# A change to a kernel

A Trainium2 kernel in raw Bass. Each change is traced through the code before it is run; then its result is given, and at the end why.

## The inputs

From the reference program:

~~~python
D_MODEL = 2048
BATCH = 1
SEQ = 256
DEPTH = 2
EXPAND = 2
D_INNER = EXPAND * D_MODEL
PLE_DIM = 256
N_MIXERS = 2
POOL_WINDOWS = (2, 4, 8, 16)
N_POOL_GROUPS = len(POOL_WINDOWS)
POOL_GROUP_DIM = D_INNER // N_POOL_GROUPS
LRU_HEADS = 16
LRU_BLOCK = D_INNER // LRU_HEADS
CONV_WIDTH = 4
LRU_C = 8.0
RMS_EPS = 1e-6
N_POOL_LAYERS = (DEPTH + 1) // 2
N_LRU_LAYERS = DEPTH // 2
MLA_HEADS = 8
MLA_NOPE = 128
MLA_ROPE = 64
MLA_QK = MLA_NOPE + MLA_ROPE
MLA_V = 128
MLA_Q_RANK = 512
MLA_KV_RANK = 512
MLA_WIDTH = MLA_HEADS * MLA_V
ROPE_THETA = 10000.0
Q_BLOCK = 128
SGU_GROUPS = 8
SGU_CHUNK = 128
SGU_WIDTH = 1024
SGU_GROUP_DIM = SGU_WIDTH // SGU_GROUPS
GLA_HEADS = 4
GLA_DK = 128
GLA_DV = 256
GLA_GATE_RANK = 16
GLA_TAU = 16.0
GLA_CHUNK = 128
GLA_WIDTH = GLA_HEADS * GLA_DV
N_BRANCH = 3
BRANCH_WIDTH = 1024
EPS = 1e-6
IN_COLS = sum(IN_SIZES)
IN_SPLITS = tuple(int(c) for c in np.cumsum(IN_SIZES)[:-1])
_drawn_inputs = setup_inputs
def setup_inputs(seed=0):
    out = dict(first_inputs(seed))
    for name, value in second_inputs(seed + 1).items():
        if name != "x":
            out[name + "_2"] = value
    return out
def setup_inputs(seed=0):
    import zlib
    import numpy as np
    out = dict(_drawn_inputs(seed))
    spreads = {}
    factors = {'conv_b': 3.203,
     'lru_ba': 8.0,
     'lru_bx': 8.0,
     'g_ple_in': 3.72,
     'norm_g_2': 8.0,
     'mla_cq_norm_2': 8.0,
     'mla_ckv_norm_2': 8.0,
     'mla_w_uq_2': 3.654,
     'mla_q_norm_2': 8.0,
     'mla_k_norm_2': 8.0,
     'sgu_v_norm_2': 8.0,
     'sgu_b_s_2': 8.0,
     'gla_w_a2_2': 5.455,
     'gla_b_a_2': 8.0,
     'gla_o_norm_2': 8.0}
    for name, (base, spread) in spreads.items():
        noise = np.random.default_rng([zlib.crc32(name.encode()), seed]).standard_normal(out[name].shape)
        drawn = base * np.exp(spread * noise) if base else spread * noise
        out[name] = __import__('jax').numpy.asarray(drawn.astype(out[name].dtype))
    for name, factor in factors.items():
        out[name] = (out[name] * factor).astype(out[name].dtype)
    return out
~~~

## The kernel

This version passes the check below. Parts that the changes do not touch are left out, as marked.

~~~python
from contextlib import ExitStack
import numpy as np
import concourse.bass as bass
from concourse import mybir
P = 128
HALF = P // 2
T = 256
D = 2048
DI = 4096
ND = D // P
NI = DI // P
PLE = 256
NP_ = PLE // P
UNIT_TILES = 8
UNIT = UNIT_TILES * P
SLOTS = 4
LOOKAHEAD = SLOTS - 1
BANKS = 4
FED = ("window", "gate", "conv", "gqk")
CHUNKS = ((0, 1), (1, 2), (2, 4), (4, 8), (8, 12), (12, 16))
MIX_ORDER = (2, 1, 0)
LRU_BANKS = 6
ALL_BANKS = 7
EPS = 1e-6
POOL_WINDOWS = (2, 4, 8, 16)
PAD = 16
TAPS = 4
HEADS = 16
A_HEADS, NOPE, ROPE, RANK = 8, 128, 64, 512
QK = NOPE + ROPE
G_HEADS, G_DK, G_TAU, LEVELS = 4, 128, 16.0, 8
S_GROUPS = 8
NEG = -1.0e30
GELU_A, GELU_C = 0.7978845608028654, 0.044715
TWO_PI = (6.28125, 0.0019353071693331003, 1.0253131677018246e-11)
LRU_C = 8.0
F32 = mybir.dt.float32
F32R = mybir.dt.float32r
ALU = mybir.AluOpType
ACT = mybir.ActivationFunctionType
class Product:
    def __init__(self, depth, operand):
        self.depth, self.operand = depth, operand
class Stage:
    def __init__(self, name, products, turns, readers):
# ... lines 46 to 59 left out
        self.by_rows = self.fed
    def bank(self, i, j):
        if self.by_rows and i == 0 and j < 3:
            return BANKS + j
        return (self.bank0 + j) % self.n_banks
    def last_unit(self, i, j):
        return self.units - 1 if self.by_rows and i == 0 else self.products[j].last_unit
    def marks_to(self, tile):
        return sum(m <= tile for m in self.marks)
class Chain:
    def __init__(self, sem):
        self.sem, self.steps = sem, 0
    def link(self, eng, ins):
        ins.then_inc(self.sem, 1)
        self.steps += 1
        eng.wait_ge(self.sem, self.steps)
class Side:
    def __init__(self, *works):
        self.works = [[w, next(w, None)] for w in works]
    def run(self, now):
        for w in self.works:
            while w[1] is not None and w[1] <= now:
                w[1] = next(w[0], None)
    def finished(self):
        return all(w[1] is None for w in self.works)
def wait(eng, sem, value):
    if value > 0:
        eng.wait_ge(sem, value)
CHANNELS = (
# ... lines 89 to 100 left out
N_CHANNELS = _at
TABLES = [("ident", P), ("masks", (LEVELS - 1) * HALF), ("tri", P), ("neg", P), ("sel", 4), ("rep1", P),
# ... lines 103 to 107 left out
N_TABLES = _at
def build(nc, weights, x_in, p_in, channels, inv_counts, tables, positions, w_a2, w_s, b_s, x_scratch,
          out):
    with ExitStack() as ctx:
        def sb(name, shape, dt=F32, into=ctx):
            return into.enter_context(nc.sbuf_tensor(name, shape, dt))
        def sem(name):
            return ctx.enter_context(nc.semaphore(name))
# ... lines 116 to 127 left out
        rms = sb("rms", [P, T])
        mean_d = sb("mean_d", [P, P])
        power = sb("power", [P, 5])
        ones_col, eps_col, eps4_col, eps128_col = (power[:, 2:3], power[:, 3:4], power[:, 1:2],
# ... lines 132 to 144 left out
        def place(name, at, shape, dt=F32):
            with ExitStack() as over:
                if at:
                    sb(f"under_{name}", [P, int(at * 256)], F32, over)
                return sb(name, shape, dt, over)[:]
# ... lines 150 to 184 left out
        banks = ctx.enter_context(nc.psum_tensor("banks", [P, BANKS, 2 * T], F32))
        ms_bank = ctx.enter_context(nc.psum_tensor("ms_bank", [P, 2 * T], F32))
        pm = ctx.enter_context(nc.psum_tensor("pm", [P, 3, 2 * T], F32))
# ... lines 188 to 196 left out
        x_updated, x_hi, x_sq, xs_ready = sem("x_updated"), sem("x_hi"), sem("x_sq"), sem("xs_ready")
        ms_ready, root_ready, rstd_ready = (sem("ms_ready"),
                                                      sem("root_ready"), sem("rstd_ready"))
        sq_used, sq_last, sq_summed, scaled = sem("sq_used"), sem("sq_last"), sem("sq_summed"), sem("scaled")
        lru_root, lru_p, lru_at, lru_m, lru_b, lru_y = (
# ... lines 202 to 225 left out
        def col(name, m, n=1):
            c = COLUMN[name]
            return chan[:, c + m:c + m + n]
        from_xs = lambda turn, k: xs[:, k, :]
        from_inner = lambda turn, k: inner[:, k, :]
        stages = []
        def stage(name, products, turns, signals, count=None, readers=None):
            s = Stage(name, products, turns, readers or "D" * len(products))
            s.layer = layer
            s.counts = {}
            s.signals, s.count = signals, count or turns * len(products)
            s.n_banks = {"lru": LRU_BANKS, "plain": ALL_BANKS}.get(name, BANKS)
            s.by_rows = s.fed or name == "squared" and layer == 1
            stages.append(s)
        for layer in range(2):
# ... lines 241 to 245 left out
            else:
                stage("conv", [Product(ND, from_xs) for _ in range(4)], NI // 4, "q p")
                lru = []
                for h in range(4):
                    lru += [Product(2, lambda turn, k, h=h: inner[:, turn * 8 + 2 * h + k, :])
                            for _ in range(4)] + [Product(ND, from_xs) for _ in range(2)]
                stage("lru", lru, HEADS // 4, "t q p", count=NI,
                      readers="AAAADD" * 4)
            stage("squared", [Product(NI, from_inner) for _ in range(4)], ND // 4, "p", readers="AAAA")
            stage("plain", [Product(NP_, lambda turn, k: xs[:, ND - NP_ + k, :]) for _ in range(16)], 1, "",
                  readers="AAAD" * 4)
            stage("gate", [Product(ND, from_xs) for _ in range(4)], ND // 4, "t q p")
# ... lines 258 to 279 left out
        COUNTED = {"t": act_ready, "q": res_ready, "p": pool_done}
# ... lines 281 to 283 left out
        for s in stages:
            bank0 = 0 if s.name in ("lru", "plain") else bank0
            s.unit0, s.bank0, s.base = unit0, bank0, dict(base)
            s.mark0, s.read0 = mark0, dict(read0)
# ... lines 288 to 290 left out
            for e in read0:
                read0[e] += s.turns * s.readers.count(e)
            for c in s.signals.split():
                base[c] += s.counts.get(c, s.count)
            s.end = dict(base)
        n_units = unit0
        assert n_units == weights.shape[0], (n_units, weights.shape)
        norms = {}
        for l in range(2):
            for which in ("enter", "out", "ple", "gate"):
                norms[l, which] = len(norms)
        for l in (2, 3):
            for which in ["enter", "cq", "ckv"] + [f"gla{h}" for h in range(G_HEADS)]:
                norms[l, which] = len(norms)
        ends = {(s.layer, s.name): s.end for s in stages}
        named = {(s.layer, s.name): s for s in stages}
        def at_unit(s, i, u):
            return s.unit0 + i * s.units + u - named[s.layer, "latent"].unit0
        def at_end(s, i, j):
            return at_unit(s, i, s.last_unit(i, j))
        def scored_at(n):
            return 4 + 6 * n
        block = ctx.enter_context(nc.Block())
        def used(s, i, u):
            return i * len(s.marks) + (s.mark0 + s.marks_to((u + 1) * UNIT_TILES))
        def used_before(s, i, u):
            if u:
                return used(s, i, u - 1)
            return used(s, i - 1, s.units - 1) if i else s.mark0
        def product_end(s, i, j):
            p = s.products[j]
            if s.by_rows and i == 0:
                return s.mark0 + len(s.marks)
            return i * len(s.marks) + (s.mark0 + s.marks_to(p.first_tile + p.depth))
        READ = {"D": dve_read, "A": act_read}
        def read_of(s, i, j):
            e = s.readers[j]
            return READ[e], i * s.readers.count(e) + (s.read0[e] + s.readers[:j + 1].count(e))
        def read_end(s):
            return read_of(s, s.turns - 1, s.width - 1)
        def product_bank(s, i, j):
            b = s.bank(i, j)
            return banks[:, b, 0:T] if b < BANKS else pm[:, b - BANKS, 0:T]
        def occupant(s, i, j):
            n, b = stages.index(s), s.bank(i, j)
            while True:
                j -= 1
                if j < 0:
                    i, j = i - 1, s.width - 1
                if i < 0:
# ... lines 341 to 344 left out
                    i, j = s.turns - 1, s.width - 1
                if s.bank(i, j) == b:
                    return s, i, j
        def events(s, i, u):
            if s.by_rows and i == 0:
                return [(0, 0)] if u == s.units - 1 else []
            if s.by_rows and i == 1 and u < 3:
                return [(0, u + 1)]
            if s.fed and i == 1 and u < 5:
                return [(1, u - 3)]
            return [(i, j) for j, p in enumerate(s.products)
                    if p.last_unit == u and not (s.fed and i == 1 and j < 2)]
        def before(s, i, j):
            return (i, j - 1) if j else (i - 1, s.width - 1)
        @block.sync
        def _(sp):
            def load(n, slot):
                if n >= n_units:
                    return
                wait(sp, lo_done, n - SLOTS + 1)
                sp.dma_start(raw[:, slot, :], weights[n]).then_inc(raw_in[slot], 16)
# ... lines 366 to 369 left out
            def store(i, j0, j1):
                s = stages[-1]
                sp.wait_ge(*read_of(s, i, j1 - 1))
                m = slice(i * 4 + j0, i * 4 + j1)
                sp.dma_start(out[:, m, :], x_buf[:, m, :]).then_inc(out_done, 16)
            for s in stages:
                def turn(i):
                    for u in range(s.units):
                        load(i * s.units + (s.unit0 + u + LOOKAHEAD),
                             (s.unit0 + u + LOOKAHEAD) % SLOTS)
# ... lines 380 to 387 left out
        def _(pe):
            def products(s, i, ready, after, side):
                tile = 0
                for j, p in enumerate(s.products):
                    bank = product_bank(s, i, j)
                    held = occupant(s, i, j)
                    if held is not None:
                        pe.wait_ge(*read_of(*held))
                    k = 0
                    while k < p.depth:
                        u, c = divmod(p.first_tile + k, UNIT_TILES)
                        n = min(p.depth - k, UNIT_TILES - c)
                        slot = (s.unit0 + u) % SLOTS
                        unit = i * s.units + (s.unit0 + u + 1)
                        if c == 0:
                            pe.wait_ge(hi_done, unit)
                        for t in range(n):
                            if ready is not None:
                                ready(j, k + t)
                            w = slice((c + t) * P, (c + t + 1) * P)
                            x = p.operand(i, k + t)
                            nc.tensor.matmul(bank, w_hi[:, slot, w], x[:, 0:T], start=(k + t == 0), stop=False)
                            nc.tensor.matmul(bank, w_hi[:, slot, w], x[:, T:2 * T], start=False, stop=False)
                        if c == 0:
                            if side is not None:
                                side.run(at_unit(s, i, u) - 1)
                            pe.wait_ge(lo_done, unit)
                        for t in range(n):
                            w = slice((c + t) * P, (c + t + 1) * P)
                            ins = nc.tensor.matmul(bank, w_lo[:, slot, w], p.operand(i, k + t)[:, 0:T],
                                                   start=False, stop=(k + t == p.depth - 1))
                        ins.then_inc(pe_mark, 1)
                        k += n
                    if after is not None and j == after[0]:
                        after[1]()
            def mean_square(l, which, source):
                wait(pe, root_ready, norms[l, which])
                for j, a in enumerate(source):
                    ins = nc.tensor.matmul(ms_bank[:, 0:T], mean_d[:, :], a,
                                           start=(j == 0), stop=(j == len(source) - 1))
                ins.then_inc(ms_ready, 1)
            def square_block(l, which, f, b):
                pe.wait_ge(x_sq, f * 4 + b + 1)
                if b == 0:
                    wait(pe, root_ready, norms[l, which])
                for j in range(4):
                    ins = nc.tensor.matmul(ms_bank[:, 0:T], mean_d[:, :], (act if b % 2 else val)[:, j, :],
                                           start=(b == j == 0), stop=(b == j == 3))
                ins.then_inc(ms_ready if b == 3 else sq_used, 1)
            def first_turn(s, operand, ready, after_unit):
                for j in range(4):
                    held = occupant(s, 0, j)
                    if held is not None:
                        pe.wait_ge(*read_of(*held))
                for u in range(s.units):
                    slot = (s.unit0 + u) % SLOTS
                    tile_of = [divmod(u * UNIT_TILES + c, 4) for c in range(UNIT_TILES)]
                    pe.wait_ge(hi_done, s.unit0 + u + 1)
                    for c, (k, j) in enumerate(tile_of):
                        if j == 0:
                            ready(k)
                        bank, w = product_bank(s, 0, j), slice(c * P, (c + 1) * P)
                        nc.tensor.matmul(bank, w_hi[:, slot, w], operand[:, k, 0:T], start=(k == 0), stop=False)
                        nc.tensor.matmul(bank, w_hi[:, slot, w], operand[:, k, T:2 * T], start=False, stop=False)
                    pe.wait_ge(lo_done, s.unit0 + u + 1)
                    for c, (k, j) in enumerate(tile_of):
                        bank, w = product_bank(s, 0, j), slice(c * P, (c + 1) * P)
                        ins = nc.tensor.matmul(bank, w_lo[:, slot, w], operand[:, k, 0:T], start=False,
                                               stop=(k == s.products[0].depth - 1))
                    ins.then_inc(pe_mark, 1)
                    after_unit(u)
            def fed_turn(s, f, which):
                def squares_between(u):
                    if f < 5 and u in (2, 4, 6):
                        square_block(s.layer, which, f, u // 2 - 1)
                first_turn(s, xs, lambda k: pe.wait_ge(xs_ready, f * ND + k + 1), squares_between)
                if f < 5:
                    square_block(s.layer, which, f, 3)
                else:
                    pe.wait_ge(sq_summed, 1)
                    mean_square(s.layer, which, [sq_sum[:, j, :] for j in range(4)])
            def turn_tiles(c, use, r, source):
                wait(pe, turn_read, (c * 3 + use) * 4 + r - 1)
                for t in range(4):
                    ins = nc.tensor.transpose(pm[:, r % 2, t * P:(t + 1) * P],
                                              source[:, t, (r // 2) * P:(r // 2 + 1) * P],
                                              tab[:, TABLE["ident"]])
                ins.then_inc(turned, 1)
            def latent_norms(c):
                yield 16
                pe.wait_ge(pool_done, ends[c + 2, "latent"]["p"])
                mean_square(c + 2, "cq", [acc[:, :]])
                yield 18
                mean_square(c + 2, "ckv", [acc_kv[:, :]])
            def gla_scored(c, n):
                h, half = divmod(n, 2)
                N = c * 2 * G_HEADS + n
                pe.wait_ge(gla_q, N + 1)
                pe.wait_ge(gla_k, N + 1)
                if n < 2:
                    pe.wait_ge(turn_read, c * 12 + 4)
                else:
                    pe.wait_ge(gla_scores_read, N - 1)
                for t in range(3 if half else 4):
                    m = 1 << (4 * half + t)
                    for chunk in range(2):
                        span = slice(chunk * P, (chunk + 1) * P)
                        second_half = g_q[:, t, span].rearrange("p (n b m) -> p n b m", b=2, m=m)[:, :, 1, :]
                        ins = nc.tensor.matmul(pm[:, half, t * P + chunk * HALF:t * P + (chunk + 1) * HALF],
                                               g_d[n % 2][:, t, span], second_half, start=True, stop=True)
                if half:
                    nc.tensor.matmul(pm[:, 1, 3 * P:4 * P], g_d[n % 2][:, 3, 0:P], g_q[:, 3, P:2 * P],
                                     start=True, stop=True)
                    wait(pe, gla_normed, c * G_HEADS + h)
                    for chunk in range(2):
                        span = slice(chunk * P, (chunk + 1) * P)
                        ins = nc.tensor.matmul(pm[:, 2, span], gqk[:, 4 + h, span], gqk[:, h, span],
                                               start=True, stop=True)
                ins.then_inc(gla_scores, 1)
            def gla_output(c, h):
                pe.wait_ge(gla_scores_read, c * 2 * G_HEADS + 2 * h + 2)
                for j in range(2):
                    v0, v1 = (g_v[:, b, h * T + j * P:h * T + (j + 1) * P] for b in range(2))
                    nc.tensor.matmul(pm[:, 2, j * T:j * T + P], v0, g_a[:, 0, :], start=True, stop=True)
                    nc.tensor.matmul(pm[:, 2, j * T + P:(j + 1) * T], v1, g_a[:, 1, :], start=True,
                                     stop=False)
                    ins = nc.tensor.matmul(pm[:, 2, j * T + P:(j + 1) * T], v0, g_a[:, 2, :],
                                           start=False, stop=True)
                ins.then_inc(gla_out, 1)
            def gla(c):
# ... lines 518 to 522 left out
                for h in range(G_HEADS):
                    ins = nc.tensor.matmul(pm[:, h // 2, (h % 2) * T:(h % 2 + 1) * T],
                                           wa2[:, h * P:(h + 1) * P], ka, start=True, stop=True)
                ins.then_inc(gla_logit, 1)
                for r in range(4):
# ... lines 528 to 535 left out
            def gla_results(c):
                for h in range(G_HEADS):
                    yield scored_at(2 * h + 2) - 2
                    gla_output(c, h)
                    yield max(scored_at(2 * h + 2), 20)
                    pe.wait_ge(gla_sq, c * G_HEADS + h + 1)
                    mean_square(c + 2, f"gla{h}", [g_sq[:, 0, :], g_sq[:, 1, :]])
            def spatial_gate(c):
# ... lines 544 to 546 left out
                for tb in range(2):
                    ins = nc.tensor.matmul(pm[:, 0, tb:tb + 1], acc[:, tb * P:(tb + 1) * P],
                                           mean_d[:, 0:1], start=(tb == 0), stop=(tb == 1),
                                           skip_group_check=True)
                ins.then_inc(sgu_ms, 1)
                for r in range(4):
# ... lines 553 to 556 left out
                for g in range(S_GROUPS):
# ... lines 558 to 564 left out
                    for chunk in range(2):
                        ins = nc.tensor.matmul(pm[:, g % 2, chunk * P:(chunk + 1) * P],
                                               s_vt[:, chunk, g * P:(g + 1) * P], w_st[:, g, :],
                                               start=True, stop=True)
                    ins.then_inc(sgu_mix, 1)
            def attention_sums(c, r):
                pe.wait_ge(att_qsq, 4 * c + r + 1)
                half = r % 2
                for tb in range(2):
# ... lines 574 to 577 left out
                    nc.tensor.matmul(pm[:, 2, at:at + 4], rope_sq, rows, start=(r == tb == 0),
                                     stop=False, skip_group_check=True)
                    for h in range(4):
                        ins = nc.tensor.matmul(pm[:, 2, at + h:at + h + 1], q_sq[:, h, tok],
                                               ones_col, start=False,
                                               stop=(r == 3 and tb == 1 and h == 3),
                                               skip_group_check=True)
                ins.then_inc(att_qms, 1)
            def attention_spread(c, r):
                pe.wait_ge(att_diag, 2 * c + r + 1)
                if r == 0:
                    pe.wait_ge(turn_read, c * 12 + 12)
                else:
                    pe.wait_ge(att_krstd, 4 * c + 2)
                for b in range(8):
                    at = (b % 2) * T + (b // 4) * P
                    ins = nc.tensor.matmul(pm[:, (b % 4) // 2, at:at + P], mean_d[:, :], diag[:, b, :],
                                           start=True, stop=True)
                ins.then_inc(att_spread, 1)
            def attention_scores(c, h):
# ... lines 598 to 604 left out
                for tb in range(2):
                    keys = slice(0, (tb + 1) * P)
                    o_ = pm[:, 0, 0:P] if tb == 0 else pm[:, 0, P:3 * P]
                    tok = slice(tb * P, (tb + 1) * P)
                    nc.tensor.matmul(o_, q_buf[:, h, tok], k_buf[:, h, keys], start=True, stop=False)
                    nc.tensor.matmul(o_, q_rope[:, 0, tok], kr[:, 0, keys], start=False, stop=False)
                    ins = nc.tensor.matmul(o_, q_rope[:, 1, tok], kr[:, 1, keys], start=False, stop=True)
                ins.then_inc(att_scores, 1)
            def attention_turn(c, h):
                g = c * A_HEADS + h
                pe.wait_ge(att_probs, g + 1)
                wait(pe, att_pt, g)
                for t in range(3):
                    ins = nc.tensor.transpose(pm[:, 1, t * P:(t + 1) * P],
                                              probs[h % 2][:, t * P:(t + 1) * P],
                                              tab[:, TABLE["ident"]])
                ins.then_inc(att_turned, 1)
            def attention_output(c, h):
                g = c * A_HEADS + h
                pe.wait_ge(att_pt, g + 1)
                wait(pe, att_done, g)
                v0, v1 = (a_v[:, b, h * P:(h + 1) * P] for b in range(2))
                nc.tensor.matmul(pm[:, 2, 0:P], v0, probs_t[:, 0:P], start=True, stop=True)
                nc.tensor.matmul(pm[:, 2, P:T], v0, probs_t[:, P:2 * P], start=True, stop=False)
                nc.tensor.matmul(pm[:, 2, P:T], v1, probs_t[:, 2 * P:3 * P], start=False, stop=True)\
                    .then_inc(att_o, 1)
            def attention(c):
# ... lines 632 to 638 left out
                pe.wait_ge(sgu_read, (c + 1) * S_GROUPS)
                nc.tensor.matmul(pm[:, 0, 0:T], tab[:, TABLE["rep1"]], ka, start=True, stop=True)
                nc.tensor.matmul(pm[:, 0, T:2 * T], tab[:, TABLE["rep2"]], ka, start=True, stop=True)\
                    .then_inc(att_rep, 1)
                for r in range(4):
# ... lines 644 to 655 left out
                    if h >= 2:
                        attention_output(c, h - 2)
                    if 1 <= h <= A_HEADS:
                        yield 80 + 3 * h
                        attention_turn(c, h - 1)
            side = None
            pe.wait_ge(consts_ready, 1)
            feeds = 0
            for n, s in enumerate(stages):
                l = s.layer
                ready = after = None
                if s.fed:
                    if l == 3:
                        pe.wait_ge(att_done, A_HEADS)
                    fed_turn(s, feeds, "ple" if s.name == "gate" else "enter")
                    feeds += 1
                elif s.name in ("squared", "wo"):
                    def ready(j, k, b=stages[n - 1].base["p"]):
                        if j == 0:
                            pe.wait_ge(pool_done, b + k + 1)
                    if s.by_rows:
                        first_turn(s, inner, lambda k: ready(0, k), lambda u: None)
                elif s.name == "plain":
                    def ready(j, k):
                        if j == 0:
                            pe.wait_ge(p_ready, l * NP_ + k + 1)
                    def out_square():
                        pe.wait_ge(pool_done, s.base["p"])
                        mean_square(l, "out", [acc[:, :]])
                    after = (3, out_square)
                elif s.name == "mix":
                    def ready(j, k):
                        if j in (1, 3, 5) and k == 0:
                            pe.wait_ge(pool_done, ends[l, ("zc", "zb", "za")[j // 2]]["p"])
                elif s.name == "gv":
                    side = Side(latent_norms(l - 2), gla(l - 2), gla_results(l - 2), spatial_gate(l - 2),
                                attention(l - 2))
                if s.name in ("uq", "ukv"):
                    pe.wait_ge(res_ready, ends[l, "latent"]["q"])
                for i in range(1 if s.by_rows else 0, s.turns):
                    if s.name == "pooled":
                        pe.wait_ge(tile_split, i * 8 + 8)
                    elif s.name == "lru":
                        pe.wait_ge(pool_done, stages[n - 1].base["p"] + i * 8 + 8)
                    products(s, i, None if i else ready, after, side)
                if s.name == "gate":
                    pe.wait_ge(pool_done, s.end["p"])
                    pe.wait_ge(sq_last, l + 1)
                    mean_square(l, "gate", [acc[:, :], val[:, 0, :]])
                if s.name == "mix":
                    assert side.finished()
                    side = None
        @block.scalar
        def _(sc):
            def split_hi(n, slot, free):
                if n >= n_units:
                    return
                sc.wait_ge(raw_in[slot], (n - slot) * 4 + 16)
                wait(sc, pe_mark, free)
                nc.scalar.activation(w_hi[:, slot, :], raw[:, slot, :], ACT.Copy).then_inc(hi_done, 1)
            def hi_tiles(f, gain, chunk):
                k0, k1 = CHUNKS[chunk]
                if f == 0:
                    sc.wait_ge(x_first[k0 // 4], 16)
                elif f == 5:
                    sc.wait_ge(*read_of(named[2, "wo"], k0 // 4, 3))
                else:
                    sc.wait_ge(x_updated, (f - 1) * len(CHUNKS) + chunk + 1)
                for k in range(k0, k1):
                    nc.scalar.activation(xs[:, k, 0:T], x_buf[:, k, :], ACT.Copy, scale=col(gain, k))\
                        .then_inc(x_hi, 1)
            def squares(f, b):
                if b >= 2:
                    sc.wait_ge(sq_used, f * 3 + b - 1)
                nc.scalar.activation((act if b % 2 else val)[:, :, :], x_buf[:, 4 * b:4 * b + 4, :], ACT.Square)\
                    .then_inc(x_sq, 1)
            def fed_turn(s, f, gain):
                def split(u):
                    n_ = s.unit0 + u + LOOKAHEAD
                    split_hi(n_, n_ % SLOTS, used_before(s, 0, u))
                if f < 5:
                    if s.name != "gate":
                        hi_tiles(f, gain, 0)
                        hi_tiles(f, gain, 1)
                        hi_tiles(f, gain, 2)
                    if f == 0:
                        split_hi(1, 1, 0)
                        split_hi(2, 2, 0)
                    squares(f, 0)
                    hi_tiles(f, gain, 3)
                    split(0)
                    squares(f, 1)
                    split(1)
                    hi_tiles(f, gain, 4)
                    split(2)
# ... lines 751 to 761 left out
            def root(l, which, width=D, eps=eps_col):
                q = norms[l, which]
                sc.wait_ge(ms_ready, q + 1)
                wait(sc, rstd_ready, q)
                nc.scalar.activation(rms[:], ms_bank[:, 0:T], ACT.Sqrt, scale=D / width,
                                     bias=eps).then_inc(root_ready, 1)
            def rope_tables():
                sc.wait_ge(rope_arg, 1)
                nc.scalar.activation(rope_sin[:], sq[:], ACT.Sin).then_inc(rope_done, 1)
                nc.scalar.activation(rope_cos[:], acc_kv[:], ACT.Sin).then_inc(rope_done, 1)
            def read_turned(c, use, r, dest, scale=None):
                sc.wait_ge(turned, (c * 3 + use) * 4 + r + 1)
                d = dest[:, r // 2, (r % 2) * 512:(r % 2 + 1) * 512]
                if scale is None:
                    ins = nc.scalar.activation(d, pm[:, r % 2, :], ACT.Copy)
                else:
                    ins = nc.scalar.activation(d, pm[:, r % 2, :], ACT.Copy, scale=scale[:, r // 2:r // 2 + 1])
                ins.then_inc(turn_read, 1)
            def latent_norms(c):
                yield 17
                root(c + 2, "cq", RANK)
                yield 19
                root(c + 2, "ckv", RANK)
            def gla_decays(c, n):
                d = g_d[n % 2]
                sc.wait_ge(gla_diff, c * 2 * G_HEADS + n + 1)
                act_chain.link(sc, nc.scalar.activation(d, d, ACT.Abs))
                nc.scalar.activation(d, d, ACT.Exp, scale=-1.0).then_inc(gla_decay, 1)
            def gla(c):
                yield -14
                sc.wait_ge(gla_arg, c + 1)
                act_chain.link(sc, nc.scalar.activation(g_e, g_x, ACT.Abs))
                yield -13
                act_chain.link(sc, nc.scalar.activation(g_e, g_e, ACT.Exp, scale=-1.0))
                yield -12
                nc.scalar.activation(g_e, g_e, ACT.Ln, bias=ones_col).then_inc(gla_exp, 1)
                for n in range(2 * G_HEADS):
                    yield scored_at(n) - 4
                    gla_decays(c, n)
            def gla_results(c):
                for r in range(4):
                    yield 1 + r
                    read_turned(c, 0, r, g_v)
                for h in range(G_HEADS):
                    yield scored_at(2 * h + 2) - 1
                    sc.wait_ge(gla_out, c * G_HEADS + h + 1)
                    nc.scalar.activation(g_sq.rearrange("p a b -> p (a b)"), pm[:, 2, :],
                                         ACT.Square).then_inc(gla_sq, 1)
                    yield max(scored_at(2 * h + 2) + 1, 21)
                    root(c + 2, f"gla{h}", 2 * P, eps128_col)
            def spatial_gate(c):
                yield 49
                sc.wait_ge(gla_scores, (c + 1) * 2 * G_HEADS)
                sc.dma_start(w_st[:], w_s[c]).then_inc(sgu_in, 16)
                sc.dma_start(b_st[:], b_s[c]).then_inc(sgu_in, 16)
                for r in range(4):
                    yield 53 + r
                    if r == 0:
                        sc.wait_ge(sgu_rstd, c + 1)
                    read_turned(c, 1, r, s_vt, s_rstd)
# ... lines 822 to 869 left out
            for n, s in enumerate(stages):
# ... lines 871 to 896 left out
                def head(i, h):
                    m = i * 8 + 2 * h
                    t = i * 4 + h
                    for j in range(4):
                        sc.wait_ge(pe_mark, product_end(s, i, 6 * h + j))
                        if j == 0:
                            wait(sc, lru_y, t - 1)
                        nc.scalar.activation(lru_act[h % 2][:, j, :], product_bank(s, i, 6 * h + j), ACT.Tanh, scale=0.5,
                                             bias=half_b[:, j // 2, m + j % 2:m + j % 2 + 1])\
                            .then_inc(act_read, 1)
                def head_decay(i, h):
                    t = i * 4 + h
                    sc.wait_ge(lru_p, t + 1)
                    nc.scalar.activation(lru_a[:, :, :], val[:, 0:2, :], ACT.Exp, scale=-1.0)
                    nc.scalar.activation(val[:, 2:4, :], val[:, 0:2, :], ACT.Exp, scale=-2.0)
                    nc.scalar.activation(lru_act[h % 2][:, 0:2, :], val[:, 0:2, :], ACT.Tanh)\
                        .then_inc(lru_at, 1)
                def head_root(i, h):
                    t = i * 4 + h
                    sc.wait_ge(lru_m, t + 1)
                    m_ = lru_act[h % 2][:, 0:2, :]
                    nc.scalar.activation(m_, m_, ACT.Sqrt, scale=1.0 / 16).then_inc(lru_root, 1)
                def turn(i):
                    for u in range(s.units):
# ... lines 921 to 935 left out
                        for i_, j in events(s, i, u):
                            m = i_ * s.width + j
                            if s.name == "plain":
                                if s.readers[j] == "D":
                                    continue
# ... lines 941 to 954 left out
                            if s.name == "latent":
                                sc.wait_ge(*read_of(s, i_, j))
                                nc.scalar.activation(latent[:, m, 0:T], val[:, j % 4, :], ACT.Copy,
                                                     scale=col(("cq_g%d" if m < 4 else "ckv_g%d")
# ... lines 959 to 961 left out
                            if s.name == "mix" and j % 2 == 0:
                                slot = (j // 2) % 2
                                sc.wait_ge(*read_of(s, i_, j))
                                nc.scalar.activation(act[:, slot, :], val[:, 2 * slot, :], ACT.Tanh,
                                                     scale=0.5).then_inc(act_ready, 1)
                            if s.name in ("silu", "gate", "za", "zc", "zb"):
                                sc.wait_ge(*read_of(s, i_, j))
                                if s.name != "gate":
                                    wait(sc, pool_done, m + (s.base["p"] - 3))
# ... lines 971 to 974 left out
                        if s.name == "squared" and i == 1 and u == 3:
                            sc.wait_ge(p_loaded, 16 * (l + 1))
                            sc.wait_ge(pe_mark, s.mark0)
                            nc.scalar.activation(xs[:, ND - NP_:ND, 0:T], p_raw[:], ACT.Copy).then_inc(p_hi, 1)
                        if s.name == "plain" and u == 1:
                            root(l, "out")
                        if s.name == "plain" and u == 3:
                            for c in range(3):
                                hi_tiles(feeds, f"g_ple_in{l}", c)
# ... lines 984 to 992 left out
                def tanh_z(i, h, j):
                    z = i * 8 + 2 * h + j
                    sc.wait_ge(*read_of(s, i, 6 * h + 4 + j))
                    wait(sc, pool_done, z + (s.base["p"] - 1))
                    nc.scalar.activation(act[:, j, :], act[:, 2 + j, :], ACT.Tanh, scale=0.5)\
                        .then_inc(act_ready, 1)
                def scale_gated(m):
                    sc.wait_ge(res_ready, m + (s.base["q"] + 1))
                    nc.scalar.activation(o_buf[:, m, :], gated[:, m, :], ACT.Copy, scale=col(f"g_ple_out{l}", m))\
                        .then_inc(scaled, 1)
                def gelu_tanh(m):
                    sc.wait_ge(inner_ready, gelus * 8 + m + 1)
                    a = act[:, m % 4, :]
                    nc.scalar.activation(a, a, ACT.Tanh, scale=GELU_A).then_inc(act_ready, 1)
# ... lines 1007 to 1019 left out
        def _(ve):
            link = lambda ins: dve_chain.link(ve, ins)
            def split_lo(n, slot):
                if n >= n_units:
                    return
                ve.wait_ge(hi_done, n + 1)
                nc.vector.tensor_tensor(w_lo[:, slot, :], raw[:, slot, :], w_hi[:, slot, :].bitcast(F32),
                                        ALU.subtract).then_inc(lo_done, 1)
            def product(s, i, j):
                ve.wait_ge(pe_mark, product_end(s, i, j))
                return product_bank(s, i, j)
            def norm(l, which, dest):
                q = norms[l, which]
                ve.wait_ge(root_ready, q + 1)
                nc.vector.reciprocal(dest[:, 0:T], rms[:]).then_inc(rstd_ready, 1)
                ve.wait_ge(rstd_ready, q + 1)
            def update(f, chunk):
                k0, k1 = CHUNKS[chunk]
                o_ = o_buf[:, k0:k1, :]
                if f in (2, 4):
                    ve.wait_ge(scaled, (f // 2 - 1) * ND + k1)
                link(nc.vector.tensor_tensor(o_, o_, rstd_r[:, None, :].broadcast_to([P, k1 - k0, T]), ALU.mult))
                nc.vector.tensor_tensor(x_buf[:, k0:k1, :], x_buf[:, k0:k1, :], o_, ALU.add)\
                    .then_inc(x_updated, 1)
            def lows(f, gain, chunk):
                for k in range(*CHUNKS[chunk]):
                    ve.wait_ge(x_hi, f * ND + k + 1)
                    nc.vector.scalar_tensor_tensor(
                        out=xs[:, k, T:2 * T], in0=x_buf[:, k, :], scalar=col(gain, k),
                        in1=xs[:, k, 0:T].bitcast(F32), op0=ALU.mult, op1=ALU.subtract)\
                        .then_inc(xs_ready, 1)
            def fed_turn(s, f, gain):
                def split(u):
                    n_ = s.unit0 + u + LOOKAHEAD
                    split_lo(n_, n_ % SLOTS)
# ... lines 1055 to 1093 left out
            def flat(a):
                return a.rearrange("p a b -> p (a b)")
# ... lines 1096 to 1113 left out
            def latent_norms(c):
                yield 18
                norm(c + 2, "cq", rstd_r)
                yield 20
                norm(c + 2, "ckv", rstd_kv)
            def gla_difference(c, n, levels):
                h, half = divmod(n, 2)
                b_ = b_cum[:, h, :]
                for t in levels:
                    span = 2 << (4 * half + t)
                    by_span = b_.rearrange("p (n s) -> p n s", s=span)
                    mid = by_span[:, :, span // 2 - 1:span // 2]
                    ins = nc.vector.tensor_tensor(
                        g_d[n % 2][:, t, :].rearrange("p (n s) -> p n s", s=span), by_span,
                        mid.broadcast_to([P, T // span, span]), ALU.subtract)
                return ins
# ... lines 1130 to 1189 left out
            def gla_results(c):
                for h in range(G_HEADS):
                    yield min(scored_at(2 * h + 3) - 1, 54) if h else 22
                    norm(c + 2, f"gla{h}", g_rstd)
                    for j in range(2):
                        ins = nc.vector.scalar_tensor_tensor(
                            out=g_o[:, 2 * h + j, :], in0=pm[:, 2, j * T:(j + 1) * T],
                            scalar=col(f"o_g{c}", j), in1=g_rstd[:], op0=ALU.mult, op1=ALU.mult)
                    ins.then_inc(gla_normed, 1)
# ... lines 1199 to 1215 left out
            def rotate(x1, x2, t1, t2, cos, sin):
                nc.vector.tensor_tensor(t1, x1, sin, ALU.mult)
                link(nc.vector.tensor_tensor(t2, x2, sin, ALU.mult))
                link(nc.vector.tensor_tensor(x1, x1, cos, ALU.mult))
                nc.vector.tensor_tensor(x1, x1, t2, ALU.subtract)
                link(nc.vector.tensor_tensor(x2, x2, cos, ALU.mult))
                return nc.vector.tensor_tensor(x2, x2, t1, ALU.add)
# ... lines 1223 to 1242 left out
            def softmax_end(c, h):
                g, p_, slot = c * A_HEADS + h, probs[h % 2], h % 2
                ve.wait_ge(att_exp, 2 * g + 2)
                link(nc.vector.reciprocal(s_inv[:, slot, :], s_sum[:, slot, :]))
                nc.vector.tensor_scalar(p_[:, 0:P], p_[:, 0:P], s_inv[:, slot, 0:1], None, ALU.mult)
                nc.vector.tensor_scalar(p_[:, P:3 * P], p_[:, P:3 * P], s_inv[:, slot, 1:2], None,
                                        ALU.mult).then_inc(att_probs, 1)
            def attention(c):
# ... lines 1251 to 1288 left out
                for h in range(A_HEADS + 1):
# ... lines 1290 to 1292 left out
                    if h < A_HEADS:
# ... lines 1294 to 1296 left out
                        softmax_start(c, h)
            nc.vector.memset(mean_d[:], 1.0 / D)
            nc.vector.memset(power[:, 0:1], -0.5)
            nc.vector.memset(power[:, 1:2], 4 * EPS)
# ... lines 1301 to 1334 left out
            for n, s in enumerate(stages):
# ... lines 1336 to 1347 left out
                def first(i, j):
# ... lines 1349 to 1379 left out
                    elif s.name == "mix":
# ... lines 1381 to 1394 left out
                        if branch:
                            ve.wait_ge(*read_of(s, i, j))
                            ins = nc.vector.tensor_tensor(sum_, sum_, v, ALU.add)
                        if branch == 2:
# ... lines 1399 to 1403 left out
                    elif s.name == "conv":
                        x_ = taps_in[:, j % 2, :]
                        nc.vector.tensor_tensor(x_[:, PAD:], product(s, i, j), rstd_x[:], ALU.mult)\
                            .then_inc(dve_read, 1)
                        ve.wait_ge(*read_of(s, i, j))
                        o_ = wide[:, m, :]
                        link(nc.vector.tensor_scalar(o_, x_[:, PAD:], col(f"conv_w{TAPS - 1}", m),
# ... lines 1411 to 1469 left out
                def gates(i, h):
                    t, m = i * 4 + h, i * 8 + 2 * h
                    ve.wait_ge(*read_of(s, i, 6 * h + 1))
                    for j in range(2):
                        d = decay[:, m + j:m + j + 1]
                        ins = nc.vector.tensor_scalar(val[:, j, :], lru_act[h % 2][:, j, :], 1.0, d,
                                                      ALU.add, ALU.mult)
                    ins.then_inc(lru_p, 1)
                def one_minus_a2(i, h):
                    t = i * 4 + h
                    ve.wait_ge(lru_at, t + 1)
                    m_ = lru_act[h % 2][:, 0:2, :]
                    nc.vector.scalar_tensor_tensor(out=m_, in0=val[:, 2:4, :], scalar=1.0, in1=m_,
                                                   op0=ALU.add, op1=ALU.mult)\
                        .then_inc(lru_m, 1)
                def scan(i, h):
                    t, m = i * 4 + h, i * 8 + 2 * h
                    ve.wait_ge(lru_b, t + 1)
                    for j in range(2):
                        ins = nc.vector.tensor_tensor_scan(
                            out=wide[:, m + j, :], data0=lru_a[:, j, :], data1=lru_act[h % 2][:, j, :],
                            initial=0.0, op0=ALU.mult, op1=ALU.add)
                    ins.then_inc(lru_y, 1)
                    ve.wait_ge(lru_y, t + 1)
                def read_z(i, h, j):
                    v = act[:, 2 + j, :]
                    nc.vector.tensor_tensor(v, product(s, i, 6 * h + 4 + j), rstd_x[:], ALU.mult)\
                        .then_inc(dve_read, 1)
                def finish_z(i, h, j):
                    z = i * 8 + 2 * h + j
                    ve.wait_ge(act_ready, z + (s.base["t"] + 1))
                    a, v = act[:, j, :], act[:, 2 + j, :]
                    link(nc.vector.scalar_tensor_tensor(out=a, in0=a, scalar=1.0, in1=v,
                                                        op0=ALU.add, op1=ALU.mult))
                    nc.vector.tensor_tensor(a, a, wide[:, z, :], ALU.mult).then_inc(res_ready, 1)
# ... lines 1505 to 1581 left out
        def _(gp):
            link = lambda ins: pool_chain.link(gp, ins)
            def split(dest, source):
                link(nc.gpsimd.tensor_copy(dest[:, 0:T], source))
                nc.gpsimd.tensor_tensor(dest[:, T:2 * T], source, dest[:, 0:T].bitcast(F32),
                                        ALU.subtract).then_inc(pool_done, 1)
# ... lines 1588 to 1600 left out
            def spatial_gate(c):
                yield 51
                gp.wait_ge(sgu_var, c + 1)
                nc.gpsimd.tensor_tensor(s_rstd, s_col, power[:, 0:1].broadcast_to([P, 2]), ALU.pow)\
                    .then_inc(sgu_rstd, 1)
            def attention(c):
                for h in range(A_HEADS):
                    g, grp = c * A_HEADS + h, h // 4
                    yield 77 + 3 * h
                    gp.wait_ge(att_roped, c + 1)
                    if h >= 2:
                        gp.wait_ge(att_scores, g - 1)
                    at = TABLE["sel"].start + h % 4
                    nc.gpsimd.tensor_scalar(qm[h % 2], q_buf[:, 8 + 2 * grp:10 + 2 * grp, :],
                                            tab[:, at:at + 1], None, ALU.mult).then_inc(att_qm, 1)
# ... lines 1616 to 1618 left out
            for n, s in enumerate(stages):
# ... lines 1620 to 1626 left out
                if s.name in ("squared", "gate", "latent", "vb"):
                    before_ = {"squared": "out", "gate": "gate", "latent": "cq"}
                    if s.name == "vb":
                        gp.wait_ge(ms_ready, norms[l, "cq"] + 1)
                    else:
                        wait(gp, ms_ready, norms[l, before_[s.name]])
                    wait(gp, sgu_ms, l - 2)
                    link(nc.gpsimd.memset(acc[:], 0.0))
                def post(i, j, group=None):
                    m = i * (4 if s.name == "mix" else s.width) + j
                    wait(gp, pool_done, m + s.base["p"])
                    if s.name == "window":
                        x_ = win[:, j % 4, :]
                        gp.wait_ge(*read_of(s, i, j))
                        wait(gp, tile_split, m - 3)
                        src = x_
# ... lines 1643 to 1660 left out
                    elif s.name == "latent":
                        gp.wait_ge(*read_of(s, i, j))
                        a, sum_ = val[:, j % 4, :], (acc if m < 4 else acc_kv)[:]
                        link(nc.gpsimd.tensor_tensor(sq[:], a, a, ALU.mult))
# ... lines 1665 to 1669 left out
                    elif s.name == "squared":
                        gp.wait_ge(*read_of(s, i, j))
                        nc.gpsimd.tensor_tensor(acc[:], acc[:], val[:, j, :], ALU.add).then_inc(pool_done, 1)
                        gp.wait_ge(pool_done, m + (s.base["p"] + 1))
# ... lines 1674 to 1679 left out
                def turn(i):
                    if s.name == "lru":
                        for h in range(4):
                            t, m = i * 4 + h, i * 8 + 2 * h
                            u_ = wide[:, m:m + 2, :]
                            gate_ = lru_act[h % 2][:, 2:4, :]
                            gp.wait_ge(*read_of(s, i, 6 * h + 3))
                            link(nc.gpsimd.tensor_tensor(gate_, gate_, ones_col[:, None, :].broadcast_to([P, 2, T]),
                                                         ALU.add))
# ... lines 1689 to 1713 left out
                def gelu_inner(m):
                    v, a = val[:, m % 4, :], act[:, m % 4, :]
                    gp.wait_ge(*read_of(s, m // 4, m % 4))
                    wait(gp, res_ready, m + (s.base["q"] - 3))
                    link(nc.gpsimd.tensor_tensor(a, v, v, ALU.mult))
                    link(nc.gpsimd.tensor_scalar(a, a, GELU_C, 1.0, ALU.mult, ALU.add))
                    nc.gpsimd.tensor_tensor(a, a, v, ALU.mult).then_inc(inner_ready, 1)
                def square_v(m):
                    gp.wait_ge(res_ready, m + (s.base["q"] + 1))
                    wait(gp, pool_done, m + s.base["p"])
                    link(nc.gpsimd.tensor_tensor(sq[:], s_v[m // 4][:, m % 4, :], s_v[m // 4][:, m % 4, :],
                                                 ALU.mult))
                    nc.gpsimd.tensor_tensor(acc[:], acc[:], sq[:], ALU.add).then_inc(pool_done, 1)
                if s.name == "window":
                    for group in range(4):
                        def group_turn(i):
                            for j in range(4):
                                post(i, j, group)
# ... lines 1732 to 1752 left out
def feature_major(a):
    t, f = a.shape
    return a.reshape(t, f // P, P).transpose(2, 1, 0)
def tiles(w):
    k, n = w.shape
    return w.reshape(k // P, P, n // P, P).transpose(2, 0, 1, 3)
def stream(parts):
    flat = np.concatenate([p.reshape(-1, P, P) for p in parts])
    return np.ascontiguousarray(flat.reshape(-1, UNIT_TILES, P, P).transpose(0, 2, 1, 3)
                                .reshape(-1, P, UNIT))
def constant_tables():
# ... lines 1764 to 1778 left out
    t["inv_freq"] = np.tile(np.float32(1.0) / np.float32(10000.0) ** exps, 4)[:, None]
    return np.ascontiguousarray(
        np.concatenate([np.broadcast_to(t[k], (P, n)) for k, n in TABLES], 1).astype(np.float32))
def kernel(**inputs):
# ... lines 1783 to 1786 left out
    def first_by_rows(w):
        return [w[:4].transpose(1, 0, 2, 3), w[4:]]
# ... lines 1789 to 1826 left out
    def columns(v):
        return v.reshape(-1, P).T
# ... lines 1829 to 1836 left out
    for l in range(2):
# ... lines 1838 to 1841 left out
        for k, g in (("q", a["mla_q_norm_2"][l]), ("k", a["mla_k_norm_2"][l])):
            named[f"g{k}_nope{l}"] = g[:NOPE]
            named[f"g{k}_r1{l}"] = np.tile(g[NOPE:NOPE + ROPE // 2], 4)
            named[f"g{k}_r2{l}"] = np.tile(g[NOPE + ROPE // 2:], 4)
# ... lines 1846 to 1865 left out
    aps = [nc.dram_tensor(k, arrays[k].shape, mybir.dt.from_np(arrays[k].dtype),
                          kind="ExternalInput").ap() for k in order]
    scratch = nc.dram_tensor("x_scratch", (P, ND, T), F32, kind="Internal").ap()
    out = nc.dram_tensor("out_x", (P, ND, T), F32, kind="ExternalOutput").ap()
# ... lines 1870 to 1874 left out
~~~

## The check

Each version is built for the chip and then run in the instruction-level simulator with its race detector on. The run must end, and the outputs must be finite and agree with the reference within bounds. A version can fail by a data race, a semaphore race, a deadlock, NaN or inf, wrong values, a read of memory that it has not written, or a refusal by the build. The simulator fills memory that was never written with NaN and refuses most reads of bytes that still belong to an earlier tile.

## Change 1, to the kernel above

~~~diff
--- before.py
+++ after.py
@@ -466,6 +466,9 @@
                 else:
                     pe.wait_ge(sq_summed, 1)
                     mean_square(s.layer, which, [sq_sum[:, j, :] for j in range(4)])
+            def keep_warm(bank, count):
+                for _ in range(count):
+                    nc.tensor.matmul(bank, mean_d[:, :], mean_d[:, :], start=True, stop=True)
             def turn_tiles(c, use, r, source):
                 wait(pe, turn_read, (c * 3 + use) * 4 + r - 1)
                 for t in range(4):
@@ -698,10 +701,16 @@
                     elif s.name == "lru":
                         pe.wait_ge(pool_done, stages[n - 1].base["p"] + i * 8 + 8)
                     products(s, i, None if i else ready, after, side)
+                if s.name == "plain":
+                    pe.wait_ge(root_ready, norms[l, "out"] + 1)
+                    keep_warm(ms_bank[:, 0:P], 18)
                 if s.name == "gate":
+                    pe.wait_ge(*read_of(s, 0, 0))
+                    keep_warm(pm[:, 0, 0:P], 10)
                     pe.wait_ge(pool_done, s.end["p"])
                     pe.wait_ge(sq_last, l + 1)
                     mean_square(l, "gate", [acc[:, :], val[:, 0, :]])
+                    keep_warm(pm[:, 0, 0:P], 20)
                 if s.name == "mix":
                     assert side.finished()
                     side = None
~~~

### Trace

1. The hunks:
   - Hunk 1 adds the PE helper `keep_warm(bank, count)`: `count` matmuls with `mean_d` as both operands, `start=True, stop=True`, no increment.
   - Hunk 2a, after the products of "plain": a PE wait on `root_ready` at `norms[l, "out"] + 1`, then 18 matmuls into `ms_bank[:, 0:P]`.
   - Hunk 2b, after the products of "gate": a PE wait on `read_of(s, 0, 0)`, 10 matmuls into `pm[:, 0, 0:P]`, then the old waits and `mean_square`.
   - Hunk 2c, after that `mean_square`: 20 more into `pm[:, 0, 0:P]`.

2. Operand legality. `mean_d = sb("mean_d", [P, P])` is F32 in SBUF. Stationary [128,128] and moving [128,128] give an output of [128,128] fp32, 512 bytes in one 2 KiB bank. `mean_square` already loads `mean_d` as the stationary operand. It is written by `nc.vector.memset(mean_d[:], 1.0 / D)`, and PE begins with `pe.wait_ge(consts_ready, 1)`. The lines that raise `consts_ready` are left out, but the first existing matmul on `mean_d` has no other visible guard against that memset. No other printed write to `mean_d` follows. Legal and written.

3. Bank layout: `banks` takes 4, `ms_bank` [P, 512] fp32 takes one, `pm` takes 3. That is 8 of 8, so `ms_bank` shares a bank with nothing, and `pm[:, 0]` is product bank 4.

4. Hunk 2a: can the warm matmuls overwrite a mean square before ScalarE has read it?
   - The norms are numbered enter, out, ple, gate: 0..3 for layer 0 and 4..7 for layer 1. PE therefore waits for 2, then 6.
   - `root` reads `ms_bank[:, 0:T]` and carries `.then_inc(root_ready, 1)` on that very activation. Value 2 means the "out" read is complete. VectorE's `norm` reads `rms`, not the bank.
   - The overwrite comes after the only printed reader.

5. Hunk 2a: can this wait hang?
   - `after = (3, out_square)` issues the "out" mean square after product 3. With depth 2, that is tile 8, the end of unit 0 of four.
   - ScalarE runs `if s.name == "plain" and u == 1: root(l, "out")`, which needs `ms_ready` q+1 (already issued by PE) and `rstd_ready` q from the earlier "enter" norm.
   - PE waits only after all 16 products, so every `pe_mark` of this stage is already queued. The ScalarE reads before `root` cover units 0 and 1 and need nothing PE holds back.
   - The old `square_block` waited for `norms[l, "ple"]`, the same number, later in the gate turn. The wait moves earlier, but its producer lies in "plain". Parts of ScalarE's `turn` are left out; the printed lines show no cycle.

6. Does the later "ple" accumulation inherit the warm data? The gate's `square_block` starts at `start=(b == j == 0)` over 0:T. That sets `first_mm`, which clears the bits of the whole bank and overwrites. The Trainium skill's PSUM page says matmuls start and complete in program order, so the 18 land first. `ms_ready` for "ple" rises on b == 3, after them, so the next `root` cannot meet a warm write.

7. Hunk 2b: who uses `pm[:, 0]` in "gate"?
   - "gate" is in FED, so `bank(0, 0)` is 4, `bank(0, 1)` is 5, `bank(0, 2)` is 6. Product (0, 3) and turns 1..3 use `(bank0 + j) % 4`, inside `banks`. Only (0, 0) sits in `pm[:, 0]`.
   - Readers are all "D", so `read_of(s, 0, 0)` gives `dve_read` at `read0 + 1`, the stage's first VectorE read; `events` lists (0, 0) first. VectorE's `first` is partly left out. The same value is what `occupant` makes the next user of a bank wait for, so the count is the stage's own release of that bank.
   - Warm writes therefore follow the read, and no bank collision is left.

8. Can the 2b wait hang? All gate products are issued by then. In turn 2, `held` in `banks` already required turn 1 reads, which follow (0, 0) in VectorE order, so the wait is already met.

9. Does 10 or 20 in `pm[:, 0]` damage an open group? Product (0, 0) closed at `stop=(k == depth - 1)`. The `mean_square` between them targets `ms_bank`, a different zero region.

10. After 2c, the next user of bank 4 for layer 0 is "conv" (0, 0): `first_turn` writes `start=(k == 0)` over 0:T, on PE after the 20. Its reader waits for `pe_mark` attached to later matmuls, so it sees only products. After layer 1, some stage lines are left out; every printed `pm` writer is PE, and the fed first turn starts its group afresh.

11. Semaphores: no increment was added, so no count shifts, and both new waits name a single incrementing engine and an exact value in its order.

12. Riskiest is the write to `ms_bank` beside ScalarE's read; `pe.wait_ge(root_ready, norms[l, "out"] + 1)` closes it. For `pm[:, 0]`, `pe.wait_ge(*read_of(s, 0, 0))` does the same. The results are discarded and later groups overwrite them. The forecast is a pass, with the unprinted stage code as the remaining doubt.

Verdict before the run: it passes the check (chance of passing: 92 in 100).

### Result

The version passed the check. It also gave the right result on a Trainium2 chip.

## Why change 1 passed

A near version failed with a data race:

~~~text
PsumBankConflict: PSUM bank conflict (core 0): Activation READ(ms_bank) and the earlier PE WRITE(ms_bank) both use PSUM bank 4, partitions 0-31, and nothing orders them: the earlier instruction is PE instruction #6313 and engine Activation is only synchronized with PE instructions through #6303.
Prior Instruction I-9408 :  PE Matmult out=[dt.float32@ms_bank_set+256:[[512, 128], [1, 128]]] in=[dt.float32@mean_d_set:[[128, 128], [1, 128]], dt.float32@mean_d_set:[[128, 128], [1, 128]]] start_tensor_calc=True stop_tensor_calc=True tile_size=(128, 128) tile_position=(0, 0) 
[cut]
~~~

From that version to this one:

~~~diff
--- before.py
+++ after.py
@@ -467,7 +467,7 @@
                     pe.wait_ge(sq_summed, 1)
                     mean_square(s.layer, which, [sq_sum[:, j, :] for j in range(4)])
-            def keep_warm(count):
+            def keep_warm(bank, count):
                 for _ in range(count):
-                    nc.tensor.matmul(ms_bank[:, T:T + P], mean_d[:, :], mean_d[:, :], start=True, stop=True)
+                    nc.tensor.matmul(bank, mean_d[:, :], mean_d[:, :], start=True, stop=True)
             def turn_tiles(c, use, r, source):
                 wait(pe, turn_read, (c * 3 + use) * 4 + r - 1)
@@ -703,11 +703,13 @@
                     products(s, i, None if i else ready, after, side)
                 if s.name == "plain":
-                    keep_warm(18)
+                    pe.wait_ge(root_ready, norms[l, "out"] + 1)
+                    keep_warm(ms_bank[:, 0:P], 18)
                 if s.name == "gate":
-                    keep_warm(10)
+                    pe.wait_ge(*read_of(s, 0, 0))
+                    keep_warm(pm[:, 0, 0:P], 10)
                     pe.wait_ge(pool_done, s.end["p"])
                     pe.wait_ge(sq_last, l + 1)
                     mean_square(l, "gate", [acc[:, :], val[:, 0, :]])
-                    keep_warm(20)
+                    keep_warm(pm[:, 0, 0:P], 20)
                 if s.name == "mix":
                     assert side.finished()
~~~

It could most easily have broken at the bank that ScalarE reads in `root`. There the activation reads `ms_bank[:, 0:T]`, and a PE write into any columns of that bank meanwhile is a conflict.

After "plain", `pe.wait_ge(root_ready, norms[l, "out"] + 1)` puts the 18 writes that stay in `ms_bank` after that read: the read itself raises `root_ready`. Around the "gate" norm the warm matmuls go to `pm[:, 0, 0:P]`, behind `pe.wait_ge(*read_of(s, 0, 0))`.

The near version wrote `ms_bank[:, T:T + P]` with no wait. The message shows that write (`ms_bank_set+256`) against an Activation read of `ms_bank` in PSUM bank 4. Columns 256 to 383 are disjoint from the 0 to 255 that `root` reads, yet they share the bank.

ScalarE was synchronized through PE #6303, and the write is #6313. Likely this is one of the 20 after the "gate" `mean_square`, whose last matmul raises `ms_ready`; the message does not name the stage. Those 20 now miss `ms_bank`.

The rule is the Trainium skill's PSUM page: two engines collide by bank and quadrant, not by address. The message agrees. The near version on a chip is not run.

The trace in hindsight. Step 4 settled the 18 writes left in `ms_bank`: `root_ready` is raised by the read itself. Step 7 did so for `pm[:, 0]`, through VectorE's first read.

Step 2 is false in "has no other visible guard against that memset". Before the first `square_block`, `first_turn` waits on `xs_ready` and `lo_done`. VectorE raises both in code that follows the memset in its queue. The conclusion stands.

Steps 5, 7 and 10 rest partly on left-out lines of ScalarE's `turn`, VectorE's `first` and the stage list. The pass settles those doubts for the simulator, and the chip run gave the right result.

To carry over. When filler matmuls are added to keep PE busy, check every other engine's reads of the whole PSUM bank they write, not just the columns. Wait on a semaphore that the read itself raises, or use a bank whose last read is already ordered.
